# A change to a kernel

A Trainium2 kernel in raw Bass. Each change is traced through the code before it is run; then its result is given, and at the end why.

## The inputs

From the reference program:

~~~python
D_MODEL = 1024
BATCH = 1
SEQ = 512
DEPTH = 1
PLE_DIM = 256
D_MIX = D_MODEL
W_GRP = D_MIX // 4
N_HEADS_GRP = 4
HEAD_DIM = W_GRP // N_HEADS_GRP
GMLP_CHUNK = 128
RGLRU_CONV = 4
RGLRU_C = 8.0
HGRN_CHUNK = 64
POOL_WINDOWS = (2, 4, 8, 16)
D_FF = 2816
FFN_CONV = 3
EPS = 1e-6
COLS_A = 2 * W_GRP
COLS_B = 2 * W_GRP
COLS_C = 4 * W_GRP
COLS_D = W_GRP
OFF_B = COLS_A
OFF_C = OFF_B + COLS_B
OFF_D = OFF_C + COLS_C
D_PROJ = OFF_D + COLS_D
DEPTH_2 = 2
HEAD_DIM_2 = 64
ATTN_Q_HEADS = 8
ATTN_KV_HEADS = 2
ATTN_GROUP = ATTN_Q_HEADS // ATTN_KV_HEADS
ATTN_WIDTH = ATTN_Q_HEADS * HEAD_DIM_2
ATTN_KV_WIDTH = ATTN_KV_HEADS * HEAD_DIM_2
WINDOW = 128
ATTN_BLOCK = 128
RWKV_HEADS = 8
RWKV_WIDTH = RWKV_HEADS * HEAD_DIM_2
DECAY_LORA = 64
ICLR_LORA = 64
GATE_LORA = 128
RWKV_SIZES = (RWKV_WIDTH, RWKV_WIDTH, RWKV_WIDTH, DECAY_LORA, ICLR_LORA, GATE_LORA)
RWKV_COLS = sum(RWKV_SIZES)
RWKV_LN_EPS = 64e-5
RET_HEADS = 8
RET_WIDTH = RET_HEADS * HEAD_DIM_2
RET_CHUNK = 128
def setup_inputs(seed=0):
    out = dict(first_inputs(seed))
    for name, value in second_inputs(seed + 1).items():
        if name != "x":
            out[name + "_2"] = value
    return out
def setup_inputs(seed=0):
    import zlib
    import numpy as np
    out = dict(_drawn_inputs(seed))
    spreads = {}
    factors = {'a_ln_g': 8.0,
     'a_ln_b': 7.787,
     'b_ba': 8.0,
     'b_bx': 8.0,
     'c_norm_g': 5.286,
     'norm2_g': 2.71,
     'norm3_g': 26.327,
     'attn_q_norm_g_2': 8.0,
     'attn_k_norm_g_2': 8.0,
     'attn_sinks_2': 147.906,
     'rwkv_w2_2': 8.0,
     'rwkv_a0_2': 3.614,
     'rwkv_k_k_2': 7.183,
     'rwkv_k_a_2': 5.912,
     'rwkv_lnx_g_2': 6.065,
     'rwkv_lnx_b_2': 5.984,
     'norm2_g_2': 2.706}
    for name, (base, spread) in spreads.items():
        noise = np.random.default_rng([zlib.crc32(name.encode()), seed]).standard_normal(out[name].shape)
        drawn = base * np.exp(spread * noise) if base else spread * noise
        out[name] = jnp.asarray(drawn.astype(out[name].dtype))
    for name, factor in factors.items():
        out[name] = (out[name] * factor).astype(out[name].dtype)
    return out
~~~

## The kernel

This version passes the check below. Parts that the changes do not touch are left out, as marked.

~~~python
from contextlib import ExitStack
import numpy as np
import concourse.bass as bass
from concourse import mybir
F32, F32R, U32 = mybir.dt.float32, mybir.dt.float32r, mybir.dt.uint32
ACT, ALU = mybir.ActivationFunctionType, mybir.AluOpType
AX = mybir.AxisListType
P = 128
T = 512
NT = T // P
D = 1024
DC = D // P
LAYERS = 2
HD = 64
CH = 64
FFC = 2816 // P
# ... lines 17 to 19 left out
DECAY = float(np.exp(-0.5))
# ... lines 21 to 23 left out
RW_PAIRS, RET_PAIRS, AT_PAIRS = 7, 8, 3
LAYER_PAIRS = RW_PAIRS + RET_PAIRS + AT_PAIRS + O_PAIRS + X_OUT + FFN_PAIRS
# ... lines 26 to 30 left out
def shape_constants():
# ... lines 32 to 47 left out
    c["xi"] = np.exp(lg[head][:, :, None] * (i[None, None, :] + 1.0))
    diff = i[None, :] - i[:, None]
    dm = np.where(diff >= 0, np.exp(lg[:, None, None] * np.maximum(diff, 0)), 0.0) * HD ** -0.5
    c["dmat"] = np.stack([dm[p::2].transpose(1, 0, 2) for p in range(2)], 1)
    c["zeta"] = np.exp(lg[None, :] * (P - 1.0 - i[:, None])) * HD ** -0.5
    c["cdecay"] = np.exp(lg[head] * P)
    row, col = (i % CH)[:, None], np.arange(CH)[None, :]
# ... lines 55 to 58 left out
    lev = [(i[:, None] // (2 * m) == i[None, :] // (2 * m)) & (i[:, None] % (2 * m) < m) & (i[None, :] % (2 * m) >= m)
           for m in (1, 2, 4, 8, 16, 32, 64)]
    c["hgmask"] = np.stack(lev + [np.eye(P, dtype=bool)], 1).astype(np.uint32)
    t = np.arange(T)
    c["reset64"] = np.tile((t % CH != 0) * 1.0, (P, 1))
# ... lines 64 to 76 left out
RWKV = [("w2", (4, P)), ("a2", (4, P)), ("g2", (4, P)), ("rwmask", (2 * CH,)), ("lev", (6, CH)),
        ("ident64", (CH,)), ("reset64", (T,))]
RETAT = [("swap", (P,)), ("cos", (T,)), ("sin", (T,)), ("xi", (4, P)), ("dmat", (2, 4, P)), ("zeta", (8,)), ("cdecay", (4,)),
         ("atmask", (NT, 2 * P))]
def build(nc, dram, out):
    ctx = ExitStack()
    with ctx:
# ... lines 84 to 126 left out
        z_rw, rw_at = place("z_rw", (14, T))
# ... lines 128 to 142 left out
        rw = {}
        for name, shape in (("kk", (T,)), ("sq", (T,)), ("kp", (T,)), ("a", (T,)), ("Lr", (T,)), ("Dl", (T,)), ("eM", (T,)),
                            ("bon", (T,)), ("AR", (NT, 2, P)), ("tokV", (NT, P)), ("tokK", (NT, P)), ("AW", (NT, 2, 2, HD)),
                            ("SCB", (2, NT, 3, CH)), ("SCK", (2, NT, 2, CH)), ("G", (2, NT, CH)), ("X", (2, NT, CH)),
                            ("Y", (2, NT, CH)), ("TL", (2, 2, NT, CH)), ("AU", (2, NT, 2, HD)), ("pc", (NT, 2)), ("stay", (14,)), ("end", (8,)), ("centre", (P,))):
# ... lines 148 to 154 left out
        mixed, _ = place("mixed", (DC, T))
# ... lines 156 to 182 left out
        bank = [ctx.enter_context(nc.psum_tensor(f"bank{s}", [P, T], F32)) for s in range(6)]
# ... lines 184 to 192 left out
        sumsq_ready, stat_ready, root_ready = sem("sumsq_ready"), sem("stat_ready"), sem("root_ready")
        xg_ready, hid_ready = sem("xg_ready"), sem("hid_ready")
        y_ready, x_in, squared = sem("y_ready"), [sem(f"x_in{c}") for c in range(DC)], sem("squared")
        h_pre, h_act = sem("h_pre"), sem("h_act")
        x_ready, hi_ready = sem("x_ready"), sem("hi_ready")
        x_final, stored = sem("x_final"), sem("stored")
        pool_turn, act_turn, pe_turn, dve_turn = sem("pool_turn"), sem("act_turn"), sem("pe_turn"), sem("dve_turn")
        s1 = {n: sem("b1_" + n) for n in (
            "z", "vT", "iev", "act1", "vn", "wm", "sv", "conv", "ri", "sig", "la", "ea", "mlt", "scan", "hx", "hl", "lf", "lv",
            "ex", "qk", "sc", "scev", "sca", "free", "ed", "edx", "kh", "qe", "khT", "khv", "o", "kv", "st", "on", "os", "osq", "pool", "dwy", "sqr",
            "gel", "sil")}
        s2 = {n: sem("rw_" + n) for n in (
            "z", "lora_in", "wa", "sig", "kks", "L", "exp", "nrm_in", "nrm", "rn", "root", "kh", "ops", "tr", "tok",
            "sc", "scev", "g1", "tl", "y", "yi", "g", "xt", "gev", "w", "wev", "au", "auev", "tq", "tev", "qev", "dd", "y0", "st",
            "yo", "gd", "ysq", "yvar", "yroot", "gate", "done")}
        s3 = {n: sem("rt_" + n) for n in (
            "z", "sw", "vT", "rot", "sc", "st", "ktr", "kz", "vt", "o", "rev", "osb", "osum", "root", "silu", "done")}
        s4 = {n: sem("an_" + n) for n in (
            "sq", "ss", "root", "kn", "kc", "sc", "mx", "p", "pn", "pT", "pTe", "o", "done")}
        o_gate, o_sig = sem("o_gate"), sem("o_sig")
        load_wait = 16
        def bc(ap, n):
            return ap.unsqueeze(2).to_broadcast([ap.shape[0], ap.shape[1], n])
        def mid(ap, n):
            return ap.unsqueeze(1).to_broadcast([ap.shape[0], n, ap.shape[1]])
        def r3(ap, k):
            return ap.rearrange("p (a b) -> p a b", a=k)
        def bits(ap):
            return ap.bitcast(F32)
# ... lines 222 to 225 left out
        def _(sp):
            def load(pairs, names, I0, index=None, from_pair=0):
                def one(i):
                    for s in range(2):
# ... lines 230 to 232 left out
                        sp.sem_inc(pe_turn, 1)
                        sp.dma_start(raw[:, s, 0:n], src[i + from_pair, s] if len(src.shape) == 4 else src[i + from_pair]).then_inc(raw_in[s], 16)
                with sp.Fori(0, pairs) as i:
# ... lines 236 to 254 left out
            with sp.Fori(0, LAYERS) as l:
# ... lines 256 to 259 left out
                for n, name in ((RW_PAIRS, "w2_rw"), (RET_PAIRS, "w2_ret"), (AT_PAIRS, "w2_at")):
                    load(n, (name, name), I, l); I = I + n
                sp.wait_ge(s2["done"], l * NT + NT)
                sp.sem_inc(pe_turn, 1)
# ... lines 264 to 275 left out
        def _(pool):
# ... lines 277 to 293 left out
            def split(pairs, widths, I0):
                with pool.Fori(0, pairs) as i:
# ... lines 296 to 313 left out
            pool.sem_inc(s1["kh"], 1)
# ... lines 315 to 356 left out
            with pool.Fori(0, LAYERS) as l:
                I = B1_PAIRS + l * LAYER_PAIRS
                split(RW_PAIRS + 1, (DC, DC), I); I = I + RW_PAIRS
                tl = rw["SCB"][:].rearrange("p h n s t -> p (h n) s t")[:, :, 0, :]
                for j in range(4):
                    high_part(0, I + 2 * j + 1, DC * P)
                    for lev in range(1, 6):
                        if lev == 3:
                            low_part(0, I + 2 * j + 1, DC * P)
                        elif lev == 4:
                            high_part(1, I + 2 * j + 1, DC * P)
                        elif lev == 5:
# ... lines 369 to 371 left out
                        elif lev > 2:
                            pool.wait_ge(s2["y"], l * 40 + 10 * j + 2 * (lev - 2))
                        pool.sem_inc(pool_turn, 1)
                        nc.gpsimd.tensor_tensor(rw["TL"][:, lev % 2].rearrange("p h n t -> p (h n) t"), tl,
                                                K["lev"][:, lev:lev + 1, :].to_broadcast([P, 8, CH]), ALU.mult)
# ... lines 377 to 390 left out
        def _(pe):
# ... lines 392 to 396 left out
            def slot(s, I, a, chunks, early=False):
                hi, lo = a
                if early:
                    pe.wait_ge(w_half[s], I + 1)
                else:
                    pe.wait_ge(w_split[s], I + 2)
                pe.wait_ge(acc_free[s], I + 1)
                pe.sem_inc(pe_turn, 1)
                n = len(chunks)
                for m, v in ((0, hi), (0, lo), (1, hi)):
                    w = (w_hi, w_lo)[m]
                    if early and m == 1:
                        pe.wait_ge(w_split[s], I + 2)
                        pe.sem_inc(pe_turn, 1)
                    for k, c in enumerate(chunks):
                        last = mm(acc[s][:], w[:, s, k * P:(k + 1) * P], v[:, c, :], v is hi and m == 0 and k == 0, m == 1 and k == n - 1)
                    if v is lo:
                        last.then_inc(hi_done[s], 1)
                last.then_inc(slot_done[s], 1)
            def late(s, I, a, chunks, ready, count, order=None):
                pe.wait_ge(w_split[s], I + 2)
                pe.wait_ge(acc_free[s], I + 1)
                pe.sem_inc(pe_turn, 1)
                n = len(chunks)
                for i, k in enumerate(order or range(n)):
                    w, c = slice(k * P, (k + 1) * P), chunks[k]
                    pe.wait_ge(ready, count + i + 1)
                    pe.sem_inc(pe_turn, 1)
# ... lines 425 to 429 left out
            def normed(pairs, I, count, stat):
                late(0, I, xg, full, xg_ready, count)
                stats(stat)
                slot(1, I, xg, full)
                slots(pairs - 1, I + 1, xg, full)
# ... lines 435 to 439 left out
            def hid_slots(I, n, count, ahead=0):
                if not ahead:
                    late(0, I, hid, range(n), hid_ready, count)
                    slot(1, I, hid, range(n))
# ... lines 444 to 462 left out
            def slots(pairs, I0, a, chunks):
                with pe.Fori(0, pairs) as i:
                    for s in range(2):
                        slot(s, I0 + i, a, chunks)
            xg, hid, yy, em = (xg_hi, xg_lo), (hid_hi, hid_lo), (y_hi, y_lo), (emb_hi, emb_lo)
            y1, y2, four = (y1_hi, y1_lo), (y2_hi, y2_lo), range(4)
            full = range(DC)
            def stats(count):
                pe.wait_ge(sumsq_ready, count)
                pe.sem_inc(pe_turn, 1)
                mm(bank[5][:], K["ones"][:], sumsq[:], True, True).then_inc(stat_ready, 1)
            def feed_forward(I, hid0, xg0, stat, ahead=0):
                for k, n in enumerate(PARTS):
                    if k == 0:
                        normed(n, I, xg0, stat)
                    else:
                        slots(n, I, xg, full)
# ... lines 480 to 485 left out
            late(0, 0, xg, full, xg_ready, 0)
            stats(1)
            slot(1, 0, xg, full)
            def pair(i):
                for s in range(2):
                    slot(s, i, xg, full)
# ... lines 492 to 524 left out
            for lev in range(8):
                pe.wait_ge(s1["qk"], lev + 1)
                for half in range(2):
                    if count >= 12:
                        pe.wait_ge(s1["sca"], count - 11)
                    elif count >= 2:
                        pe.wait_ge(s1["scev"], count - 1)
                    elif count == 0:
                        pe.wait_ge(s1["gel"], 1)
                    for tile in range(2):
                        for j in range(2):
                            for p in range(2):
                                sl = slice((2 * half + tile) * P, (2 * half + tile + 1) * P)
                                r = slice(p * HD, (p + 1) * HD)
                                kk, qq = (m1[("tc", "th")[lev % 2]], m1[("tb", "tg")[lev % 2]]) if lev < 7 else (m1["te"], z[:, 6:8, :])
                                last = mm(bank[2 * (count % 2) + p][:, (2 * tile + j) * P:(2 * tile + j + 1) * P],
                                          kk[r, j, sl], qq[r, j, sl], True, True)
# ... lines 542 to 548 left out
                if lev == KH_LEV:
                    pe.wait_ge(s1["kh"], 1)
# ... lines 551 to 556 left out
                if 2 <= lev < 6:
                    if lev == 2:
                        pe.wait_ge(y_ready, 4)
                    for s in range(2):
                        slot(s, B1_IN + lev - 2, yy, four)
# ... lines 562 to 592 left out
            slot(1, B1_IN + X_OUT, yy, rest)
            slots(X_OUT - 1, B1_IN + X_OUT + 1, yy, rest)
            I = feed_forward(B1_IN + 2 * X_OUT, 0, DC, 2, 10)
            late(0, I, xg, full, xg_ready, 2 * DC)
            stats(3)
            slot(1, I, em, range(2))
            with pe.Fori(1, PE_PAIRS) as i:
                slot(0, I + i, xg, full, early=True)
                slot(1, I + i, em, range(2), early=True)
            stats(4)
            with pe.Fori(0, LAYERS) as l:
                I = B1_PAIRS + l * LAYER_PAIRS
                def after(name, j, k, per):
                    pe.wait_ge(s2[name], l * 4 * per + j * per + k)
                    pe.sem_inc(pe_turn, 1)
                def part(s, I, lo, hi):
                    for k in range(lo, hi):
                        if k == 0:
                            pe.wait_ge(w_half[s], I + 1)
                            pe.sem_inc(pe_turn, 1)
                            pe.wait_ge(acc_free[s], I + 1)
                            pe.sem_inc(pe_turn, 1)
                        if k == 2 * DC:
                            pe.wait_ge(w_split[s], I + 2)
                            pe.sem_inc(pe_turn, 1)
# ... lines 618 to 626 left out
                def chunk(n, c):
                    return slice(n * P + c * CH, n * P + (c + 1) * CH)
                def col(n):
                    return slice(n * CH, (n + 1) * CH)
                def other(p, c):
                    return half[c if p == 0 else 1 - c]
                def lora(j):
                    mm(bank[0][:], K["w2"][0:HD, j, :], z_rw[0:HD, 12, :], True, True)
                    mm(bank[5][:], K["a2"][HD:P, j, :], z_rw[HD:P, 12, :], True, True).then_inc(s2["wa"], 1)
                def sums(j, k):
# ... lines 637 to 639 left out
                    to, frm, at = bank[k // 2], rw[("sq", "bon")[k // 2]], slice(k % 2 * 2 * P, (k % 2 + 1) * 2 * P)
# ... lines 641 to 643 left out
                def variance(j):
                    after("ysq", j, 1, 1)
                    head_sums(bank[3][:], rw["Lr"][:]).then_inc(s2["yvar"], 1)
                    mm(bank[2][:], K["g2"][:, j, :], z_rw[:, 13, :], True, True).then_inc(s2["gate"], 1)
                def rwkv_pair(j):
                    F = I + 2 * j
                    G, X, Y, AU, AW, SCB, SCK = (rw[k] for k in ("G", "X", "Y", "AU", "AW", "SCB", "SCK"))
                    passes = 0
                    def fill(k):
                        nonlocal passes
                        while k:
                            s, lo = passes // 24, passes % 24
                            n = min(k, 24 - lo)
                            part(s % 2, F + s // 2, lo, lo + n)
                            passes, k = passes + n, k - n
# ... lines 659 to 665 stand in the diff
                    for n in range(NT):
                        last = nc.tensor.transpose(bank[5][:, n * P:(n + 1) * P], rw["bon"][:, n * P:(n + 1) * P], K["ident"][:])
                    last.then_inc(s2["tr"], 1)
                    if j > 0:
                        after("yroot", j - 1, 1, 1)
                    after("ops", j, 1, 1)
                    for n in range(NT):
                        for p, c in both:
                            last = mm(bank[3 + p][half[c], n * P:(n + 1) * P], rw["eM"][half[p], chunk(n, c)],
                                      rw["AR"][half[p], n, :, half[c]], True, True)
                    last.then_inc(s2["sc"], 1)
                    for n in range(NT):
                        nc.tensor.transpose(bank[1][:, n * P:(n + 1) * P], rw["Dl"][:, n * P:(n + 1) * P], K["ident"][:])
                    after("tok", j, 1, 2)
                    for n in range(NT):
                        for p, c in both:
                            last = mm(bank[(5, 0)[p]][half[c], n * P:(n + 1) * P], rw["kp"][half[p], chunk(n, c)],
                                      rw["AR"][half[p], n, :, half[c]], True, True)
                    last.then_inc(s2["sc"], 1)
                    if j > 0:
                        after("gd", j - 1, 1, 1)
# ... lines 687 to 689 left out
                    fill(14)
                    for lev in range(1, 6):
# ... lines 692 to 695 left out
                        else:
                            after("xt", j, 2 * (lev - 1), 8)
                        for n in range(NT):
                            for p, c in corners:
                                last = mm(bank[1 + p][other(p, c), col(n)], rw["TL"][half[c], lev % 2, p, n, :], X[half[c], p, n, :], True, True)
                        last.then_inc(s2["y"], 2)
                        if lev == 2:
                            fill(3)
                            after("scev", j, 4, 4)
                            for n in range(NT):
                                for p, c in corners:
                                    last = mm(bank[(5, 0)[p]][other(p, c), col(n)],
# ... lines 708 to 714 stand in the diff
                            fill(5)
                        after("gev", j, 2 * lev - 1, 11)
                        after("yi", j, 2 * lev, 10)
                        for n in range(NT):
                            for p, c in corners:
                                h = other(p, c)
                                last = mm(bank[3 + p][half[c], col(n)], Y[h, p, n, :], G[h, p, n, :], True, True)
                        last.then_inc(s2["g"], 2)
                        fill(5)
                    after("wev", j, 1, 1)
                    after("gev", j, 11, 11)
                    for n in range(NT):
                        for p, c in corners:
                            h = other(p, c)
                            last = mm(bank[p][half[c], n * P:(n + 1) * P], G[h, p, n, :],
                                      AW[h, n, p].rearrange("p a b -> p (a b)"), True, True)
                    last.then_inc(s2["au"], 1)
                    fill(4 if j < 3 else 2)
# ... lines 733 to 738 left out
                    fill(2 if j < 3 else 1)
# ... lines 740 to 747 left out
                    fill(4 if j < 3 else 2)
# ... lines 749 to 751 left out
                    if j < 3:
                        fill(1)
# ... lines 754 to 760 left out
                    for i in range(1, 2 * NT):
# ... lines 762 to 770 left out
                            sums(j + 1, 5 - i)
                        elif i < 2 * NT - 1 and passes < 96:
                            fill(1)
                    last.then_inc(s2["yo"], 1)
                late(0, I, xg, full, xg_ready, DC * (2 * l + 3))
                stats(2 * l + 5)
                slot(1, I, xg, full)
                with pe.Fori(1, 3) as i:
                    for s in range(2):
                        slot(s, I + i, xg, full)
                pe.wait_ge(s2["lora_in"], l + 1)
                pe.sem_inc(pe_turn, 1)
# ... lines 783 to 795 stand in the diff
                I = I + RET_PAIRS
                def query_sums(i):
                    pe.wait_ge(s4["sq"], AT_PAIRS * l + i + 1)
                    pe.sem_inc(pe_turn, 1)
                    for c in range(2 * i, 2 * i + 2):
                        last = head_sums(bank[c][:], an["sq"][:, c, :])
                    last.then_inc(s4["ss"], 1)
                def key_sums():
                    pe.wait_ge(s4["sq"], AT_PAIRS * l + AT_PAIRS)
                    pe.sem_inc(pe_turn, 1)
                    head_sums(bank[4][:], an["sq"][:, 4, :])
                    for n in range(NT):
                        last = nc.tensor.transpose(bank[5][:, n * P:(n + 1) * P], z_at[:, 5, n * P:(n + 1) * P], K["ident"][:])
                    last.then_inc(s4["ss"], 1)
                slot(0, I, xg, full)
                slot(1, I, xg, full)
                variance(3)
                slot(0, I + 1, xg, full)
                slot(1, I + 1, xg, full)
                query_sums(0)
                slot(0, I + 2, xg, full)
                after("done", 3, 1, 1)
                query_sums(1)
                slot(1, I + 2, xg, full)
                I = I + AT_PAIRS
                pe.wait_ge(s4["root"], AT_PAIRS * l + 1)
                pe.sem_inc(pe_turn, 1)
                pe.wait_ge(s2["done"], l * NT + NT)
                pe.sem_inc(pe_turn, 1)
                pe.wait_ge(retat_in, load_wait * len(RETAT) * (l + 1))
                pe.sem_inc(pe_turn, 1)
                O = I
                def after(sems, name, n, k=1, per=1):
                    pe.wait_ge(sems[name], (l * NT + n) * per + k)
                    pe.sem_inc(pe_turn, 1)
# ... lines 831 to 834 left out
                def values(n):
                    if n == 0:
                        pe.wait_ge(s4["root"], AT_PAIRS * l + AT_PAIRS)
                        pe.sem_inc(pe_turn, 1)
# ... lines 839 to 850 left out
                for n in range(NT):
# ... lines 852 to 857 left out
                    else:
                        slot(0, F, xg, full)
# ... lines 860 to 864 left out
                    if n > 0:
                        after(s3, "root", n - 1)
# ... lines 867 to 869 left out
                    slot(1, F, y1, four)
# ... lines 871 to 883 left out
                    slot(0, F + 1, xg, full)
# ... lines 885 to 892 left out
                    slot(1, F + 1, y1, four)
                I = O + 2 * NT
                for n in range(NT):
                    F = I + 2 * n
                    slot(0, F, xg, full)
                    if n == 0:
                        pe.wait_ge(s3["done"], l * NT + NT)
                        pe.sem_inc(pe_turn, 1)
                    slot(1, F, y2, four)
                    slot(0, F + 1, xg, full)
# ... lines 903 to 909 left out
                    slot(1, F + 1, y2, four)
# ... lines 911 to 913 left out
                    if n > 0:
                        after(s4, "done", n - 1)
# ... lines 916 to 923 left out
                slot(0, I, xg, full)
                pe.wait_ge(s4["done"], l * NT + NT)
                pe.sem_inc(pe_turn, 1)
                slot(1, I, y1, four)
                with pe.Fori(1, DC) as j:
                    slot(0, I + j, xg, full)
                    slot(1, I + j, y1, four)
# ... lines 931 to 935 left out
        def _(dve):
# ... lines 937 to 939 left out
            def tt(o, a, b, op=ALU.mult):
                return v.tensor_tensor(o, a, b, op)
            def done(s, I):
# ... lines 943 to 954 left out
            def add_to_x(I0, rounds=None, final=False):
# ... lines 956 to 961 left out
                for j in range(DC):
                    done(j % 2, I0 + j // 2)
# ... lines 964 to 974 left out
            def scaled(s, I, dst):
                done(s, I)
                return tt(dst, acc[s][:], rstd[:])
            def hidden(j, gate, val, h=None):
                h = ffn["h"][:] if h is None else h
                tt(h, gate, val)
                dve.drain()
                splitted(hid_hi[:, j, :], hid_lo[:, j, :], h).then_inc(hid_ready, 1)
            def swiglu(I, pre0, rounds):
                for k, n in enumerate(PARTS):
                    with dve.Fori(0, n) as i:
# ... lines 986 to 1121 left out
            for j in range(2):
                tt(r3(m1["tg"][:, j, :], NT), r3(bank[j][:], NT), mid(K["bs"][:, j, :], NT), ALU.add)
# ... lines 1124 to 1145 left out
            def chosen(lev):
                for half in range(2):
                    dve.wait_ge(s1["sc"], 2 * lev + half + 1)
                    for p in range(2):
                        v.copy_predicated(att[:, half, p], mid(K["hgmask"][:, lev, :], 4), r3(bank[2 * half + p][:], 4))
# ... lines 1151 to 1169 left out
            def partial(i):
                for s in range(2):
                    done(s, B1_IN + i)
# ... lines 1173 to 1231 left out
            for k, n in enumerate(PARTS):
# ... lines 1233 to 1236 left out
                with dve.Fori(0, n) as i:
# ... lines 1238 to 1265 left out
            def embedding(j):
                dve.wait_ge(h_act, FFC + j + 1)
                done(1, I + j)
# ... lines 1269 to 1303 left out
            with dve.Fori(0, LAYERS) as l:
# ... lines 1305 to 1311 left out
                def shifted(i, s, j):
                    h, zj = bank[2 + s], z_rw[:, j, :]
# ... lines 1314 to 1319 left out
                def after(name, j, k, per):
                    dve.wait_ge(s2[name], l * 4 * per + j * per + k)
                def say(name, k=1):
                    dve.drain()
                    dve.sem_inc(s2[name], k)
                def in_chunks(ap):
                    return ap.rearrange("p (i t) -> p i t", t=CH)
                kk, sq, kp, ra, Lr, Dl, eM, bon = (rw[k][:] for k in ("kk", "sq", "kp", "a", "Lr", "Dl", "eM", "bon"))
                A_, R_ = rw["AR"][:, :, 0, :], rw["AR"][:, :, 1, :]
                def decays(j, step):
                    zr, zk = z_rw[:, j, :], z_rw[:, 4 + j, :]
                    if step == 1:
                        after("sig", j, 1, 1)
                        dve.sem_inc(dve_turn, 1)
                        v.tensor_tensor_scan(Lr, K["reset64"][:], eM, 0.0, ALU.mult, ALU.add)
                        dve.drain()
                    elif step == 2:
                        tt(eM, Lr, eM, ALU.subtract)
                        v.tensor_scalar(rw["end"][:], in_chunks(Lr)[:, :, CH - 1], -DECAY, None, ALU.mult)
                        say("L")
                    elif step == 4:
                        after("sig", j, 1, 1)
                        dve.sem_inc(dve_turn, 1)
                        v.tensor_scalar(kp, ra, -1.0, pcol(V_KA + j, 1), ALU.add, ALU.mult)
                        dve.drain()
                    elif step == 5:
                        v.scalar_tensor_tensor(kp, kp, 1.0, zk, ALU.add, ALU.mult)
                        dve.drain()
                    elif step == 6:
                        v.scalar_tensor_tensor(bon, zr, pcol(V_RK + j, 1), kp, ALU.mult, ALU.mult)
                        say("nrm_in")
                def gated(j):
                    zk = z_rw[:, 4 + j, :]
                    after("yroot", j, 1, 1)
                    dve.sem_inc(dve_turn, 1)
                    v.scalar_tensor_tensor(zk, zk, pcol(V_LNG + j, 1), Lr, ALU.mult, ALU.mult)
                    dve.drain()
                    v.scalar_tensor_tensor(zk, zk, pcol(V_LNB + j, 1), z_rw[:, j, :], ALU.add, ALU.add)
                    dve.drain()
                    after("gate", j, 1, 1)
                    tt(zk, zk, bank[2][:])
                    say("gd")
                def high(j):
                    v.tensor_copy(y1_hi[:, j, :], z_rw[:, 4 + j, :])
                    dve.drain()
                def low(j):
                    tt(y1_lo[:, j, :], z_rw[:, 4 + j, :], bits(y1_hi[:, j, :]), ALU.subtract)
                    say("done")
                def norms(j):
                    after("nrm", j, 1, 1)
# ... lines 1370 to 1375 stand in the diff
                        scaled(s, F + k, z_rt[:, 4 * j + 2 * k + s, :]).then_inc(acc_free[s], 1)
# ... lines 1377 to 1404 stand in the diff
                        say("scev")
                    raw = [r3(bank[3 + p][:], NT)[:, :, 0:CH] for p in range(2)]
                    for p in range(2):
                        tt(raw[p], raw[p], mid(K["lev"][:, 0, :], NT))
                    dve.drain()
                    first = [rw["G"][:, 0].rearrange("p n t -> p (n t)"), rw["AU"][:].rearrange("p h n s t -> p (h n s t)")[:, 0:NT * CH]]
                    for p in range(2):
                        tt(r3(first[p], NT), raw[p], mid(K["ident64"][:], NT), ALU.add)
                    dve.drain()
                    for p in range(2):
                        v.transpose(rw["X"][:, p].rearrange("p n t -> p (n t)"), first[p])
                    say("g1")
                    take(0, 0)
                    for lev in range(1, 6):
                        after("y", j, 2 * lev, 10)
                        for p in range(2):
                            tt(rw["Y"][:, p], r3(bank[1 + p][:, 0:T // 2], NT), mid(K["ident64"][:], NT), ALU.add)
                        say("yi", 2)
# ... lines 1423 to 1425 left out
                        elif lev == 2:
                            take(1, 0)
                        elif lev == 4 and j > 0:
                            low(j - 1)
                        elif lev == 5:
# ... lines 1431 to 1433 left out
                        if lev < 5:
# ... lines 1435 to 1438 left out
                            say("xt", 2)
                        if lev == 1:
                            key_scores(1)
                        elif lev == 3 and j > 0:
                            high(j - 1)
                        elif lev == 4 and j < 3:
# ... lines 1445 to 1447 left out
                    say("auev")
# ... lines 1449 to 1453 left out
                    say("st")
                    after("tev", j, 1, 1)
                    for c in range(2):
                        rc = rw["AR"][:, :, 1, c * CH:(c + 1) * CH]
                        tt(rc, rc, r3(bank[c][:], NT)[:, :, 0:HD], ALU.add)
                    say("qev")
                    for i in range(1, 2 * NT - 1):
# ... lines 1461 to 1463 left out
                        v.scalar_tensor_tensor(rw["S"][:, i + 1, :], rw["S"][:, i, :], rw["pc"][:, n, c:c + 1],
                                               bank[2 + c][:, n * HD:(n + 1) * HD], ALU.mult, ALU.add)
                        say("st")
                    if j < 3:
                        norms(j + 1)
                    if j == 3:
                        after("tl", j, 6, 6)
                    take(1, 1)
                rw_order = (12, 13, 0, 4, 8, 1, 5, 9, 2, 6, 10, 3, 7, 11)
                for i in range(RW_PAIRS):
                    for s in range(2):
                        shifted(i, s, rw_order[2 * i + s])
                    if i == 0:
                        dve.sem_inc(s2["z"], 1)
                    if i == 2:
                        dve.sem_inc(s2["z"], 1)
                    if i == 3:
                        for step in range(1, 3):
                            decays(0, step)
# ... lines 1483 to 1488 stand in the diff
                I = I + RET_PAIRS
                ms(an["k"][:, :, 0:P])
                def normalise_queries(i):
                    dve.wait_ge(s4["root"], AT_PAIRS * l + i + 1)
                    for c in (2 * i, 2 * i + 1):
                        v.scalar_tensor_tensor(z_at[:, c, :], z_at[:, c, :], pcol(V_GQ, 1), an["rs"][:, c, :], ALU.mult, ALU.mult)
                for i in range(AT_PAIRS):
                    for s in range(2):
                        scaled(s, I + i, z_at[:, 2 * i + s, :]).then_inc(acc_free[s], 1)
                    if i == 0:
                        gated(3)
# ... lines 1500 to 1510 left out
                def gate(i, first):
# ... lines 1512 to 1514 left out
                def branch(i, first, dst):
                    dve.wait_ge(o_sig, l * O_PAIRS + i + 1)
                    done(1, first + i)
# ... lines 1518 to 1524 left out
                def after(sems, name, n, k=1, per=1):
                    dve.wait_ge(sems[name], (l * NT + n) * per + k)
                def say(sems, name):
                    dve.drain()
                    dve.sem_inc(sems[name], 1)
                def rotated(n):
# ... lines 1531 to 1534 left out
                    tt(rt["t2"][:], r3(bank[0][:], 4), sinn)
# ... lines 1536 to 1539 left out
                    tt(rt["t2"][:], r3(bank[1][:], 4), sinn)
# ... lines 1541 to 1543 left out
                    say(s3, "rot")
                rotated(0)
                for n in range(NT):
                    gate(2 * n, O)
                    after(s3, "sc", n)
                    for p in range(2):
                        tt(rt["ST"][:, p], r3(bank[2 + p][:], 4), K["dmat"][:, p])
                    tt(r3(rt["kz"][:], 8), r3(bank[4][:], 8), bc(K["zeta"][:], HD))
                    say(s3, "kz")
                    dve.wait_ge(s4["root"], AT_PAIRS * l + AT_PAIRS)
# ... lines 1554 to 1559 left out
                    branch(2 * n, O, mixed[:, 2 * n, :])
                    after(s3, "o", n)
                    v.tensor_copy(rt["o"][:], r3(bank[0][:], 4))
# ... lines 1563 to 1565 left out
                    say(s3, "osb")
                    for p in range(2):
                        r = slice(p * HD, (p + 1) * HD)
                        tt(rt["R"][r, :, r], rt["R"][r, :, r], r3(bank[1][r, :], 4)[:, :, r], ALU.add)
                    say(s3, "rev")
                    gate(2 * n + 1, O)
                    if n < NT - 1:
                        rotated(n + 1)
                    after(s3, "root", n)
# ... lines 1575 to 1580 left out
                    branch(2 * n + 1, O, mixed[:, 2 * n + 1, :])
                    say(s3, "done")
                ms(an["v"][:])
                dve.drain()
                def attended(n):
                    after(s4, "o", n)
                    v.tensor_copy(an["o"][:], r3(bank[4][:], 4))
                    dve.drain()
                    splitted(tile_of(y1_hi, 0, 4, n), tile_of(y1_lo, 0, 4, n), an["o"][:])
                    say(s4, "done")
                for n in range(NT):
                    def add_branch(k):
                        j = 2 * n + k
                        branch(DC + j, O, ffn["sq"][:])
                        tt(mixed[:, j, :], mixed[:, j, :], ffn["sq"][:], ALU.add)
# ... lines 1596 to 1598 left out
                    for p in range(2):
                        hs = slice(4 * p, 4 * p + 4)
                        for b in range(2):
                            v.scalar_tensor_tensor(an["s"][:, p, 2 * b:2 * b + 2, :], r3(bank[2 * p + b][:], 2), HD ** -0.5, mid(mask, 2),
# ... lines 1603 to 1610 left out
                        say(s4, "mx")
                        if n == 0 and p == 0:
                            gate(DC, O)
                    if n > 0:
                        gate(DC + 2 * n, O)
                    for p in range(2):
# ... lines 1617 to 1623 left out
                        say(s4, "pn")
# ... lines 1625 to 1627 left out
                    gate(DC + 2 * n + 1, O)
                    add_branch(1)
                attended(NT - 1)
                with dve.Fori(0, DC) as j:
                    gate(2 * DC + j, O)
                    branch(2 * DC + j, O, ffn["h"][:])
                    tt(ffn["h"][:], ffn["h"][:], mixed[:, j, :], ALU.add)
# ... lines 1635 to 1645 left out
        def _(act):
            def fn(o, i, f, **kw):
                return nc.scalar.activation(o, i, f, **kw)
# ... lines 1649 to 1675 left out
            def gates(n, pre0, f, name, src="t"):
                table(name)
                with act.Fori(0, n) as i:
# ... lines 1679 to 1740 left out
            for lev in range(7):
# ... lines 1742 to 1746 left out
                if lev == 0:
                    act.wait_ge(s1["vT"], 2)
                    for b in range(2):
                        last = fn(z[:, 16 + b, :], bank[4 + b][:], ACT.Copy)
                    last.then_inc(s1["iev"], 1)
                if lev == 1:
# ... lines 1753 to 1755 left out
                    for j in range(2):
                        last = fn(sml[:, 56 + 4 * j:60 + 4 * j], r3(m1["td"][:, j, 0:T], NT)[:, :, P - 1], ACT.Exp)
                    last.then_inc(s1["edx"], 1)
                if lev == KH_LEV + 1:
                    act.wait_ge(s1["khT"], 1)
                    for n in range(NT - 1):
                        last = fn(states(n), bank[4 + n // 2][:, (n % 2) * 2 * P:(n % 2 + 1) * 2 * P], ACT.Copy)
                    last.then_inc(s1["khv"], 1)
            for lev in (5, 6):
# ... lines 1765 to 1767 left out
                for half in range(2):
                    act.wait_ge(s1["sc"], 2 * lev + half + 1)
                    for p in range(2):
                        for r in range(0, P, 2 * m):
                            last = fn(att[r:r + m, half, p, :, r + m:r + 2 * m], r3(bank[2 * half + p][r:r + m, :], 4)[:, :, r + m:r + 2 * m], ACT.Copy)
# ... lines 1773 to 1810 left out
            with act.Fori(0, LAYERS) as l:
# ... lines 1812 to 1815 left out
                fn(z_rw[0:HD, 12, :], z_rw[0:HD, 12, :], ACT.Tanh)
                fn(z_rw[:, 13, :], z_rw[:, 13, :], ACT.Sigmoid).then_inc(s2["lora_in"], 1)
                vec2 = K["vec2"]
                def after(name, j, k, per):
                    act.wait_ge(s2[name], l * 4 * per + j * per + k)
                    act.sem_inc(act_turn, 1)
                def vcol(k):
                    return vec2[:, k:k + 1]
                def sigmoids(j):
                    after("wa", j, 1, 1)
                    fn(rw["eM"][:], bank[0][:], ACT.Sigmoid, bias=vcol(V_W0 + j))
                    fn(rw["a"][:], bank[5][:], ACT.Sigmoid, bias=vcol(V_A0 + j)).then_inc(s2["sig"], 1)
                def keys(j):
                    fn(rw["kk"][:], z_rw[:, 4 + j, :], ACT.Identity, scale=vcol(V_KK + j))
                    fn(rw["sq"][:], z_rw[:, 4 + j, :], ACT.Square, scale=vcol(V_KK + j)).then_inc(s2["kks"], 1)
                def exponentials(j):
                    after("L", j, 1, 1)
                    fn(rw["AR"][:, :, 0, :], r3(rw["eM"][:], NT), ACT.Exp, scale=-DECAY)
                    act.drain()
                    fn(rw["eM"][:], rw["Lr"][:], ACT.Exp, scale=DECAY)
                def to_end(j):
                    for i in range(8):
                        at = slice(i * CH, (i + 1) * CH)
                        fn(rw["Dl"][:, at], rw["Lr"][:, at], ACT.Exp, scale=DECAY, bias=rw["end"][:, i:i + 1])
                def swapped(p, src):
                    G = rw["G"][:, p].rearrange("p n t -> p (n t)")
                    if p == 0:
                        last = fn(G, src, ACT.Copy)
                    else:
                        for c in range(2):
                            last = fn(G[(1 - c) * HD:(2 - c) * HD, :], src[c * HD:(c + 1) * HD, :], ACT.Copy)
                    last.then_inc(s2["gev"], 1)
                def read_out(j):
                    after("yo", j, 1, 1)
                    y = z_rw[:, 4 + j, :].rearrange("p (n c t) -> p n c t", n=NT, c=2)
                    for c in range(2):
                        fn(y[:, :, c, :], r3(bank[4 + c][:, 0:T // 2], NT), ACT.Copy)
                def spread(j):
                    act.drain()
                    fn(rw["Lr"][:], z_rw[:, 4 + j, :], ACT.Square).then_inc(s2["ysq"], 1)
                    after("yvar", j, 1, 1)
                    rsqrt(rw["Lr"][:], bank[3][:], HD, 1).then_inc(s2["yroot"], 1)
                def rwkv_pair(j):
                    if j > 0:
                        read_out(j - 1)
                    fn(rw["AR"][:, :, 1, :], r3(rw["Lr"][:], NT), ACT.Exp, scale=-DECAY).then_inc(s2["exp"], 1)
                    after("rn", j, 1, 1)
                    rsqrt(bank[0][:], bank[0][:], 1).then_inc(s2["root"], 1)
# ... lines 1864 to 1866 left out
                    fn(rw["tokV"][:].rearrange("p n e -> p (n e)"), bank[0][:], ACT.Copy)
                    fn(rw["tokK"][:].rearrange("p n e -> p (n e)"), bank[5][:], ACT.Copy).then_inc(s2["tok"], 1)
                    after("tr", j, 2, 2)
                    fn(rw["AW"][:, :, 0, 0, :], r3(bank[2][:], NT)[:, :, 0:HD], ACT.Copy)
                    for c in range(2):
                        fn(rw["AW"][(1 - c) * HD:(2 - c) * HD, :, 1, 0, :], r3(bank[2][c * HD:(c + 1) * HD, :], NT)[:, :, HD:P], ACT.Copy)
                    for p in range(2):
                        last = fn(rw["SCB"][:, p, :, 2, :], r3(bank[1][:], NT)[:, :, p * HD:(p + 1) * HD], ACT.Copy)
                    last.then_inc(s2["tok"], 1)
                    after("g1", j, 1, 1)
                    swapped(1, rw["AU"][:].rearrange("p h n s t -> p (h n s t)")[:, 0:NT * CH])
                    if j < 3:
                        table(SIGMOID)
# ... lines 1880 to 1897 stand in the diff
                    after("tq", j, 1, 1)
                    for c in range(2):
                        last = fn(rw["T"][:, :, c, :], r3(bank[c][:], NT)[:, :, HD:P], ACT.Copy)
                    last.then_inc(s2["tev"], 1)
                    if j < 3:
                        keys(j + 1)
                        exponentials(j + 1)
                        to_end(j + 1)
                act.wait_ge(s2["z"], 2 * l + 2)
                act.sem_inc(act_turn, 1)
                keys(0)
                sigmoids(0)
# ... lines 1910 to 1929 left out
                for i in range(2):
                    root_of(i + 1, [(an["rs"][:, c, :], c) for c in (2 * i, 2 * i + 1)]).then_inc(s4["root"], 1)
                root_of(3, [(an["k"][:, 0, P:], 4)])
                fn(z_at[:, 5, :], bank[5][:], ACT.Copy).then_inc(s4["root"], 1)
# ... lines 1934 to 1936 left out
                def after(sems, name, n, k=1, per=1):
                    act.wait_ge(sems[name], (l * NT + n) * per + k)
                    act.sem_inc(act_turn, 1)
                for n in range(NT):
                    after(s3, "vT", n)
                    fn(rt["vt"][:], bank[5][:], ACT.Copy).then_inc(s3["vt"], 1)
                    if n > 0:
                        after(s3, "done", n - 1)
# ... lines 1945 to 1949 left out
                    rsqrt(rt["sq"][:], r3(bank[4][:], 4), HD, 0).then_inc(s3["root"], 1)
                    table(SIGMOID)
                    after(s4, "kn", n)
                    for kv in range(2):
                        r, q, at_n = slice(kv * HD, (kv + 1) * HD), slice((1 - kv) * HD, (2 - kv) * HD), slice(n * P + P, n * P + 2 * P)
                        last = fn(an["k"][q, kv, at_n], an["k"][r, kv, at_n], ACT.Copy)
# ... lines 1956 to 1960 left out
                for n in range(NT):
                    for p in range(2):
# ... lines 1963 to 1969 left out
                        if p == 0:
                            if n > 0:
                                after(s4, "o", n - 1)
                            fn(an["v"][:, 0, :], an["v"][:, 1, :], ACT.Copy)
                            act.drain()
                            fn(an["v"][:, 1, :], z_at[:, 5, n * P:(n + 1) * P], ACT.Copy)
                    table(SIGMOID)
                    gate_sigmoid(DC + 2 * n)
                    for p in range(2):
                        after(s4, "pT", n, p + 1, 2)
                        for b in (2 * p, 2 * p + 1):
                            last = fn(an["pT"][:, 2 * b:2 * b + 2].rearrange("p a b c -> p (a b c)"), bank[b][:], ACT.Copy)
# ... lines 1982 to 1985 left out
                with act.Fori(0, DC) as i:
# ... lines 1987 to 2007 left out
def lay_out(a):
# ... lines 2009 to 2020 left out
    both = [c for j in range(FFC) for c in (j, FFC + j)]
# ... lines 2022 to 2043 left out
    for l in range(LAYERS):
# ... lines 2045 to 2055 left out
        gate, up = slots(w["w_ffn_gate"]).reshape(FFC, P, DC * P), slots(w["w_ffn_up"]).reshape(FFC, P, DC * P)
        pairs, at = np.stack([gate, up], 1), 0
# ... lines 2058 to 2084 left out
~~~

## The check

Each version is built for the chip and then run in the instruction-level simulator with its race detector on. The run must end, and the outputs must be finite and agree with the reference within bounds. A version can fail by a data race, a semaphore race, a deadlock, NaN or inf, wrong values, a read of memory that it has not written, or a refusal by the build. The simulator fills memory that was never written with NaN and refuses most reads of bytes that still belong to an earlier tile.

## Change 1, to the kernel above

~~~diff
--- before.py
+++ after.py
@@ -659,7 +659,7 @@
                     fill(14)
                     if j > 0:
                         variance(j - 1)
-                    fill(10)
+                    fill(12 if j < 3 else 10)
                     after("kh", j, 1, 1)
                     for n in range(NT):
                         mm(bank[0][:, n * P:(n + 1) * P], z_rw[:, 8 + j, n * P:(n + 1) * P], rw["centre"][:], True, True)
@@ -708,7 +708,6 @@
                                               SCK[half[c], p, n, 0, :], rw["tokV"][half[c], n, half[p]], True, True)
                             last.then_inc(s2["w"], 1)
                         elif lev == 3 and j < 3:
-                            fill(2)
                             after("wev", j, 1, 1)
                             lora(j + 1)
                         else:
@@ -783,13 +782,15 @@
                 pe.wait_ge(layer_in, load_wait * (1 + len(RWKV)) * (l + 1))
                 pe.sem_inc(pe_turn, 1)
                 lora(0)
-                with pe.Fori(3, RW_PAIRS - 1) as i:
+                with pe.Fori(3, RW_PAIRS - 2) as i:
                     for s in range(2):
                         slot(s, I + i, xg, full)
-                slot(0, I + RW_PAIRS - 1, xg, full)
+                slot(0, I + RW_PAIRS - 2, xg, full)
                 for k in range(3, -1, -1):
                     sums(0, k)
-                slot(1, I + RW_PAIRS - 1, xg, full)
+                slot(1, I + RW_PAIRS - 2, xg, full)
+                for s in range(2):
+                    slot(s, I + RW_PAIRS - 1, xg, full)
                 I = I + RW_PAIRS
                 for j in range(4):
                     rwkv_pair(j)
@@ -1370,6 +1371,29 @@
                     dve.sem_inc(dve_turn, 1)
                     v.tensor_scalar(bank[0][:], bank[0][:], 1e-24, None, ALU.max)
                     say("rn")
+                def front(j):
+                    zr, zk, zv = z_rw[:, j, :], z_rw[:, 4 + j, :], z_rw[:, 8 + j, :]
+                    if j == 0:
+                        norms(0)
+                    after("exp", j, 1, 1)
+                    tt(bon, kp, Dl)
+                    v.tensor_copy(rw["pc"][:], R_.rearrange("p n (c t) -> p n c t", c=2)[:, :, :, CH - 1])
+                    dve.drain()
+                    tt(R_, r3(zr, NT), R_)
+                    tt(kp, kp, eM)
+                    dve.drain()
+                    tt(zr, bank[1][:], zv)
+                    after("root", j, 1, 1)
+                    tt(kk, kk, bank[0][:])
+                    say("kh")
+                    v.scalar_tensor_tensor(A_, r3(kk, NT), -1.0, A_, ALU.mult, ALU.mult)
+                    tt(ra, ra, kk)
+                    dve.drain()
+                    tt(Dl, ra, Dl)
+                    tt(eM, ra, eM)
+                    say("ops")
+                    if j > 0:
+                        gated(j - 1)
                 def rwkv_pair(j):
                     F = I + 2 * j
                     def take(s, k):
@@ -1377,28 +1401,8 @@
                     def key_scores(p):
                         tt(rw["SCK"][:, p].rearrange("p n s t -> p n (s t)"), r3(bank[(5, 0)[p]][:], NT), mid(K["rwmask"][:], NT))
                         say("scev")
-                    zr, zk, zv = z_rw[:, j, :], z_rw[:, 4 + j, :], z_rw[:, 8 + j, :]
-                    if j == 0:
-                        norms(0)
-                    after("exp", j, 1, 1)
-                    tt(bon, kp, Dl)
-                    v.tensor_copy(rw["pc"][:], R_.rearrange("p n (c t) -> p n c t", c=2)[:, :, :, CH - 1])
-                    dve.drain()
-                    tt(R_, r3(zr, NT), R_)
-                    tt(kp, kp, eM)
-                    dve.drain()
-                    tt(zr, bank[1][:], zv)
-                    after("root", j, 1, 1)
-                    tt(kk, kk, bank[0][:])
-                    say("kh")
-                    v.scalar_tensor_tensor(A_, r3(kk, NT), -1.0, A_, ALU.mult, ALU.mult)
-                    tt(ra, ra, kk)
-                    dve.drain()
-                    tt(Dl, ra, Dl)
-                    tt(eM, ra, eM)
-                    say("ops")
                     if j > 0:
-                        gated(j - 1)
+                        front(j)
                     after("sc", j, 1, 2)
                     for p in range(2):
                         tt(rw["SCB"][:, p, :, 0:2, :].rearrange("p n s t -> p n (s t)"), r3(bank[3 + p][:], NT), mid(K["rwmask"][:], NT))
@@ -1483,6 +1487,8 @@
                     if i == 4:
                         for step in range(4, 7):
                             decays(0, step)
+                    if i == RW_PAIRS - 2:
+                        front(0)
                 I = I + RW_PAIRS
                 for j in range(4):
                     rwkv_pair(j)
@@ -1880,18 +1886,18 @@
                     for lev in range(1, 6):
                         if lev == 3 and j < 3:
                             sigmoids(j + 1)
+                        if lev == 2:
+                            after("w", j, 1, 1)
+                            for p in range(2):
+                                last = fn(rw["AW"][:, :, p, 1, :], r3(bank[(5, 0)[p]][:, 0:T // 2], NT), ACT.Copy)
+                            last.then_inc(s2["wev"], 1)
                         for p in range(2):
                             if lev < 5:
                                 after("xt", j, 2 * (lev - 1) + p + 1, 8)
                             else:
                                 after("g", j, 2 * (lev - 1) + p + 1, 10)
                             swapped(p, bank[3 + p][:, 0:T // 2])
-                        if lev == 2:
-                            after("w", j, 1, 1)
-                            for p in range(2):
-                                last = fn(rw["AW"][:, :, p, 1, :], r3(bank[(5, 0)[p]][:, 0:T // 2], NT), ACT.Copy)
-                            last.then_inc(s2["wev"], 1)
-                        elif lev == 3 and j < 3:
+                        if lev == 3 and j < 3:
                             table(LOG_EXP)
                     after("au", j, 1, 1)
                     fn(rw["AU"][:, 0].rearrange("p n s t -> p (n s t)"), bank[0][:], ACT.Copy).then_inc(s2["auev"], 1)
~~~

### Trace

1. Hunks, in order.
 a. PE `rwkv_pair`: `fill(10)` becomes `fill(12 if j < 3 else 10)`; touches `acc[s]`, `w_half`, `acc_free`.
 b. PE level 3: `fill(2)` before the `wev` wait is removed.
 c. PE projection: the Fori stops at `RW_PAIRS - 2`. `sums(0, k)` now sits inside pair 5, and pair 6 follows it. Banks 0 and 1.
 d. DVE: new `front(j)`, holding the old opening of `rwkv_pair`: banks 0 and 1, `kh`, `ops`, rows j, 4+j, 8+j of `z_rw`.
 e. DVE `rwkv_pair`: calls `front(j)` only for j > 0.
 f. DVE projection: `front(0)` after i == 5, before `shifted(6, ...)`.
 g. ACT: at level 2 the `AW` copies and `wev` come before `swapped`.

2. Hunks a and b, count of passes. For j < 3 the old order gives 14+10 = 24, then 38, level 1 43 and 48, level 2 51 and 56, level 3 `fill(2)` 58, then 63. The new order gives 26, 40, 45, 50, 53, 58, 63. From level 3 on they agree, so the 96 total stays. For j = 3 the removed `fill(2)` was guarded by `j < 3` and the 10 remains.

3. New crossings. Pass 24 now falls before `kh`: `part(1, F, 0, 2)` waits `w_half[1]` and `acc_free[1]`. For j > 0 the releasing `take(1, 1)` ends the previous DVE `rwkv_pair`, ahead of `front(j)`, so it does not depend on `kh`. Passes 48 and 49 now fall after the level 1 `g`: slot 0 of F+1 needs `take(0, 0)`, which DVE runs before its level 1, and `high_part(0, I + 2 * j + 1, ...)`, which Pool issues before its first level. By the end of level 2 slot 0 of F+1 stands at pass 10, below the `w_split` wait at `2 * DC` = 16. No cycle appears.

4. Hunk c. `sums(0)` needs `sq` and `bon`. `bon` comes from `decays(0, 6)` at i == 4, and PE issues pairs 3 and 4 in the Fori and slot 0 of pair 5 beforehand. DVE needs only pairs up to 4 to reach `say("nrm_in")`. Banks 0 and 1: bank 0 was read by `sigmoids(0)`, whose `sig` DVE waits for before `nrm_in`. The inner waits of `sums` are left out, but its order against these producers is feasible.

5. Hunks d and f, inputs. `rw_order` is (12, 13, 0, 4, 8, 1, 5, 9, 2, 6, 10, 3, 7, 11). Rows 0, 4 and 8 are written at i = 1 and 2, so `front(0)` at i = 5 has its `zr`, `zk`, `zv`. Row 7 and row 11, written at i = 6, belong to j = 3. `front` closes over `kk`, `bon`, `A_`, `R_`, all defined above it. Operands are those of the old block.

6. Can `front(0)` deadlock? It waits `nrm` (PE after slot 0 of pair 5), `exp` and `root`. ACT reaches `exp` through `z` (second increment at i == 2), `wa` from `lora(0)`, and `L` from i == 3. `root` follows `rn`, which `norms(0)` says. None needs pair 6. PE's pair 6 slots need `acc_free` from `shifted(5, ...)`, already issued. It progresses.

7. Now the reverse side: what used to be ordered by the late `kh` and `ops`? Before, DVE finished all `shifted` calls and only then said `ops` for j = 0. Now `ops` is said before `shifted(6, 0)` and `shifted(6, 1)`. `shifted` uses `h, zj = bank[2 + s], z_rw[:, j, :]`: bank 2 for s = 0, bank 3 for s = 1. Does PE touch those banks while `shifted(6, 1)` works?

8. PE for j = 0: `fill(14)`, `fill(12)`, `after("kh", 0, 1, 1)`, centred matmuls into bank 0, transposes of `bon` into bank 5, then `after("ops", j, 1, 1)`, then `mm(bank[3 + p][half[c], ...])`, which writes bank 3 with p = 0. `kh` and `ops` are already at their counts when `front(0)` ends. The `yroot` wait is under `j > 0`. So only the accumulator handshake can hold this write back.

9. That handshake: `fill(14)` needs `acc_free[0]` from `shifted(6, 0)`, and `part(1, F, 0, 2)` needs `acc_free[1]` from `shifted(6, 1)`. Thus bank 2 is ordered, since DVE had moved on to the second call. Bank 3 is ordered only if `acc_free[1]` is raised by the last access to `h`. The six body lines of `shifted` are left out.

10. What the printed lines say about that body: `h` is a full bank of scratch, and a token shift needs the normalised projection at two time offsets. In the printed form of an accumulator release, `scaled(s, I + i, z_at[...]).then_inc(acc_free[s], 1)`, the increment rides on the instruction that drains `acc[s]`. With that form `acc_free[1]` rises when `h` has been written, and the reads of `h` that form `zj` come after it. PE then passes `part(1, F, 0, 2)` and, with no other DVE wait, reaches the bank 3 write. The Trainium skill's page PSUM — Partial Sum Buffer says two engines in one bank and quadrant collide and must be semaphore-guarded by bank. Here no count covers the last DVE read of bank 3. If the release sits on the last read instead, the pair is ordered; that is the open part.

11. Other banks for j = 0: bank 4 is not used by `shifted`; banks 5, 0 and 1 are used after `sig` and `kh`. ACT's first use of bank 2 follows `tr` count 2, later on PE. Nothing else opens.

12. Hunk g. `w` for level 2 is issued by PE after `scev` count 4, which DVE says at level 1 in `key_scores(1)`. It precedes PE's level 2 wait on `gev` 2*2-1 = 3, which ACT supplies at level 1. Waiting for `w` before the level 2 swaps closes no loop. At level 3 PE's `lora` overwrites banks 0 and 5 only after `wev`. `AW` readers of the previous pair precede through `au`, whose wait ACT makes at the end of that pair. This closes.

13. Later pairs: `front(j)` for j > 0 stands where the old block stood, with `gated(j - 1)` last, and `variance` and `gd` keep their order. No fault is found there.

14. Weighing. Counts, moved waits and the earlier `wev` hold. The weak place is bank 3 in the first pair of each layer: `ops` no longer follows the last `shifted`, and only `acc_free[1]` stands between DVE's reads and PE's scores. With the release on the draining instruction this is a data race on a PSUM bank. The forecast is that race, with real doubt because the release line is left out.

Verdict before the run: it fails with a data race (chance of passing: 42 in 100).

### Result

The version failed with a data race.

~~~text
PsumBankConflict: PSUM bank conflict (core 0): PE WRITE(bank3) and the earlier DVE READ(bank3) both use PSUM bank 5, partitions 0-31, and nothing orders them: the earlier instruction is DVE instruction #633 and engine PE is only synchronized with DVE instructions through #631.
Prior Instruction I-10005 : DVE TensorScalarPtr out=[dt.float32@z_rw_104_set+5633:[[7168, 128], [1, 511]]] in=[dt.float32@bank3_set:[[512, 128], [1, 511]], dt.float32@vec2_63_set+11:[[52, 128], [1, 1]], dt.float32@z_rw_104_set+5633:[[7168, 128], [1, 511]]] op0=AluOpType.mult reverse0=False op1=AluOpType.add reverse1=False apply_transpose=False is_tensor_scalar_addr=False is_scalar_tensor_tensor=True is_tensor_tensor_scan=False negate_second_output=False 
Current Instruction I-3981 :  PE Matmult out=[dt.float32@bank3_set:[[512, 64], [1, 128]]] in=[dt.float32@rw_AR_124_set:[[1024, 64], [128, 2], [1, 64]], dt.float32@rw_eM_122_set:[[512, 64], [1, 64]]] start_tensor_calc=True stop_tensor_calc=True tile_size=(64, 64) tile_position=(0, 0) 
~~~

## Trying a fix

Step 10 found this: the PE write is the score matmul into `bank3`, physical bank 5; DVE #633 is the read in `shifted(6, 1)`, and PE is ordered only through #631. For j = 0, `ops` must be raised after the last `shifted`, covering banks 2 and 3.

~~~diff
--- before.py
+++ after.py
@@ -1392,6 +1392,6 @@
                     tt(Dl, ra, Dl)
                     tt(eM, ra, eM)
-                    say("ops")
                     if j > 0:
+                        say("ops")
                         gated(j - 1)
                 def rwkv_pair(j):
@@ -1490,4 +1490,6 @@
                     if i == RW_PAIRS - 2:
                         front(0)
+                if True:
+                    say("ops")
                 I = I + RW_PAIRS
                 for j in range(4):
~~~

PE waits for `ops` before the bank 3 scores, and that count now follows a drain after `shifted(6, 1)`. It is still raised once per pair. Pair 6 needs no `ops`, so no cycle forms, and `kh` stays early. The remaining risk is a second fault that this race hid, in the moved passes or in the earlier `wev`; the trace found none there, so a pass is likely. Chance of passing: 84 in 100.

The patched version passed the check.

The pass confirms that the first scores now follow the drained last `shifted`. The fault is cured, not hidden; the patched version was not run on a chip. It gives up the overlap of the last projection reads with PE work behind `ops`, while `kh` stays early. "covering banks 2 and 3" asks too much: only `bank3` was reported, and step 9 has bank 2 ordered. The other hunks passed together, untested singly. The body of `shifted` is left out; that #633 belongs to `shifted(6, 1)` follows from the message, whose output in `z_rw` starts at 5633 = 11 × 512 + 1, in row 11, the last entry of `rw_order`.

## Why change 1 failed

The deciding rule comes from the Trainium skill's page PSUM — Partial Sum Buffer: guard by bank × quadrant, not by address. Before the change, the old block ran inside `rwkv_pair(0)`, after every `shifted`, so its `ops` covered their bank reads. The result on a chip could be harmed: that page gives `PSUM_COLLISION` and wrong read data when the two accesses overlap in time. In the message the two also share bytes of `bank3`, so a score written before the DVE read would be read in place of the projection.

The trace in hindsight. The forecast was right, and by the real cause. Steps 7 to 10 decided it. Recounted: passes 26, 40, 45, 50, 53, 58, 63 agree with the old order from 58; slot 0 of F+1 stands at 58 − 48 = 10; `gev` 3 is 1 + 2. Steps 9 and 10 rested on the left-out body of `shifted`, with the release guessed from `scaled`. The result settles that doubt: the DVE read comes after the last point with which PE is synchronized. In step 8, "only the accumulator handshake can hold this write back" is too wide: the `w_half` and `w_split` waits in `part` can hold it back too, but the message shows that none of PE's waits covers a DVE instruction after #631. Step 4 left the inner waits of `sums` open, and the patched version passes with that reordering in it.

To carry over. When a block whose semaphore also told another engine that earlier PSUM readers had finished is moved ahead of the last loop trip, list that trip's reads and writes of PSUM banks and find which remaining wait covers the last one. An accumulator release covers it only if it is raised at or after that access.
